# A change to a kernel

A Trainium2 kernel in raw Bass. Each change is traced through the code before it is run; then its result is given, and at the end why.

## The inputs

From the reference program:

~~~python
D_MODEL = 1024
BATCH = 1
SEQ = 256
DEPTH = 2
GRID_W = 64
CTX_LEN = 256
N_MIXERS = 4
ALPHA = (2 * DEPTH) ** 0.25
BETA = (8 * DEPTH) ** -0.25
LN_EPS = 1e-5
SHORT_CONV = 3
MOD_CHUNKS = 6
HY_ORDER = 2
HY_BANDS = 8
HY_EMB = 1 + 2 * HY_BANDS
HY_FILTER_W = 64
HY_TARGET = 1e-2
HY_FAST = 0.3
HY_SLOW = 1.5
RW_HEAD = 64
RW_HEADS = D_MODEL // RW_HEAD
RW_DECAY_LORA = 64
RW_AAA_LORA = 64
RW_GATE_LORA = 160
RW_GN_EPS = 64e-5
SSD_INNER = 2 * D_MODEL
SSD_HEAD = 64
SSD_HEADS = SSD_INNER // SSD_HEAD
SSD_STATE = 128
SSD_GROUPS = 4
SSD_CHUNK = 64
GDN_HEAD = 128
GDN_QK_HEADS = D_MODEL // GDN_HEAD
GDN_V_HEADS = 2 * GDN_QK_HEADS
GDN_CHUNK = 64
FFN_DENSE = 2816
N_EXPERTS = 8
TOP_K = 2
FFN_EXPERT = 3584
F32 = jnp.float32
kernel_name = 'hybrid_hyena_rwkv7_ssd_gdn_moe_trunk'
~~~

The reference program's inputs, by name, type and shape:

~~~text
x: float32 [1, 256, 1024]
c: float32 [1, 1024]
ctx: float32 [1, 256, 1024]
c_ctx: float32 [1024]
mod_w: float32 [2, 1024, 6144]
mod_b: float32 [2, 6144]
ln_g: float32 [2, 2, 1024]
ln_b: float32 [2, 2, 1024]
hy_w_in: float32 [1024, 3072]
hy_b_in: float32 [3072]
hy_conv_w: float32 [3, 3072]
hy_conv_b: float32 [3072]
hy_f_w1: float32 [17, 64]
hy_f_b1: float32 [64]
hy_f_w2: float32 [64, 64]
hy_f_b2: float32 [64]
hy_f_freq: float32 [2, 64]
hy_f_w3: float32 [64, 4096]
hy_decay: float32 [4, 1024]
hy_skip: float32 [2, 1024]
hy_w_out: float32 [1024, 1024]
hy_b_out: float32 [1024]
rw_mu: float32 [6, 1024]
rw_w_rkv: float32 [3, 1024, 1024]
rw_w0: float32 [2, 1024]
rw_w1: float32 [2, 1024, 64]
rw_w2: float32 [2, 64, 1024]
rw_a0: float32 [2, 1024]
rw_a1: float32 [2, 1024, 64]
rw_a2: float32 [2, 64, 1024]
rw_g1: float32 [1024, 160]
rw_g2: float32 [160, 1024]
rw_k_k: float32 [1024]
rw_k_a: float32 [1024]
rw_r_k: float32 [16, 64]
rw_lnx_g: float32 [1024]
rw_lnx_b: float32 [1024]
rw_w_out: float32 [1024, 1024]
ssd_w_in: float32 [1024, 5184]
ssd_conv_w: float32 [3, 3072]
ssd_conv_b: float32 [3072]
ssd_dt_bias: float32 [2, 32]
ssd_A_log: float32 [2, 32]
ssd_d_skip: float32 [32]
ssd_norm_g: float32 [2048]
ssd_w_out: float32 [2048, 1024]
gdn_w_in: float32 [1024, 6208]
gdn_conv_w: float32 [3, 4096]
gdn_dt_bias: float32 [2, 16]
gdn_A_log: float32 [2, 16]
gdn_norm_g: float32 [128]
gdn_w_out: float32 [2048, 1024]
ffn_w13: float32 [1, 1024, 5632]
ffn_w2: float32 [1, 2816, 1024]
moe_router: float32 [1, 1024, 8]
moe_w13: float32 [1, 8, 1024, 7168]
moe_w2: float32 [1, 8, 3584, 1024]
~~~

## The kernel

This version passes the check below. Parts that the changes do not touch are left out, as marked.

~~~python
from contextlib import ExitStack
import math
import numpy as np
import concourse.bass as bass
from concourse import mybir
F32 = mybir.dt.float32
F32R = mybir.dt.float32r
I32 = mybir.dt.int32
U32 = mybir.dt.uint32
ALU = mybir.AluOpType
ACT = mybir.ActivationFunctionType
AXX = mybir.AxisListType.X
P = 128
D = 1024
# ... lines 15 to 19 left out
ALPHA = (2 * DEPTH) ** 0.25
# ... lines 21 to 25 left out
FT = FFN // P
# ... lines 27 to 31 left out
N_EXP = 8
FE = 3584
EC = 4
EW = FE // EC
EH = EW // 2
EF = EW // P
SMALL = 64
PAIRS = N_EXP // 2
LEVELS = (2, 4, 8, 16)
HC = C // 2
# ... lines 42 to 48 left out
PIECES = 4
# ... lines 50 to 128 left out
def _pair_steps():
# ... lines 130 to 151 left out
    ahead_act += ["value_copy", "next_high", "query_copy", "gate"]
# ... lines 153 to 159 left out
def _expert_loads():
    loads = []
    for c in range(EC):
        loads += [("gate", c, 0), ("gate", c, 1), ("up", c, 0), ("up", c, 1)]
# ... lines 164 to 172 left out
def _expert_steps():
    def pieces(name, ns=range(PIECES)):
        return [f"{name}_{i}" for i in ns]
# ... lines 176 to 187 stand in the diff
        if c:
            ready = PIECES - (c == last)
            dve += pieces(f"low_down{c - 1}", range(ready)) + [f"h{c}"] + pieces(f"low_down{c - 1}", range(ready, PIECES))
    pe += [f"turned{last}"] + pieces(f"down{last - 1}", [3]) + ["gathered"] + pieces(f"down{last}")
    for names, kind in ((act, "high"), (dve, "low")):
        names += pieces(f"{kind}_down{last}", [0, 1]) + [f"hidden_{kind}{last}_0", f"{kind}_down{last}_2"]
        names += [f"hidden_{kind}{last}_1", f"{kind}_down{last}_3"]
    act += ["small_x"]
    dve += ["large_yield", "large_added"]
# ... lines 197 to 207 stand in the diff
def one(steps, name):
    names = STEPS[steps]
    assert names[PLACE[steps] % len(names)] == name, (steps, name, names[PLACE[steps] % len(names)])
# ... lines 211 to 214 left out
        self.eng, self.sem, self.n = eng, sem, 0
# ... lines 216 to 263 left out
def build(nc, a, out, consts):
    ctx = ExitStack()
    with ctx, nc.allow_non_contiguous_dma(reason="a few short columns"):
        sems = {}
        def sem(name):
            if name not in sems:
                sems[name] = ctx.enter_context(nc.semaphore(name))
            return sems[name]
        arena = ctx.enter_context(nc.sbuf_tensor("arena", [P, ARENA], F32))
        bank = [ctx.enter_context(nc.psum_tensor(f"bank{i}", [P, 512], F32)) for i in range(8)]
# ... lines 274 to 297 left out
        before, slot_no = common[:, 5 * P + N_EXP:6 * P + N_EXP], common[:, 6 * P + N_EXP:]
# ... lines 299 to 440 left out
        last = mark()
# ... lines 442 to 451 left out
        XTOK = sb(2, D)
# ... lines 453 to 472 left out
        stat = sb(2, 4)
        halves, whole = sb(2, 12), sb(2, 2)
# ... lines 475 to 496 left out
        small_hid = arena[:, mark() + EW:mark() + EW + EF * SMALL].rearrange("p (f t) -> p f t", t=SMALL)
# ... lines 498 to 500 left out
        rowg, rowb = (arena[:, high_at[3] + D * i:high_at[3] + D * i + D] for i in range(2))
# ... lines 502 to 557 left out
        def settle(eng):
            eng.sem_inc(sem("settled"), 1)
# ... lines 560 to 570 left out
        def step(eng, steps, name, item):
            eng.wait_ge(sem(steps), (item + 1) * len(STEPS[steps]) + STEPS[steps].index(name) + 1)
        def skip_to(eng, steps, name, item, done=None):
# ... lines 574 to 576 left out
            eng.sem_inc(sem(steps), names.index(name) - first)
# ... lines 578 to 584 left out
        def _(sp):
# ... lines 586 to 729 left out
            def load_large(couple, e, first=False):
                for q, (kind, c, half) in enumerate(LOADS):
                    kind0, c0, half0 = LOADS[(q - ERN) % len(LOADS)]
                    if q < ERN:
                        step(sp, "expert_products", f"small_{kind0}{c0}_{half0}", couple - 1)
                    else:
                        step(sp, "expert_products", f"{kind0}{c0}_{2 * half0 + 1}", couple)
# ... lines 737 to 739 left out
            def load_small(couple, e):
                for q, (kind, c, half) in enumerate(LOADS):
                    kind0, c0, half0 = LOADS[(q - ERN) % len(LOADS)]
                    if q < ERN:
                        step(sp, "expert_products", f"{kind0}{c0}_{2 * half0 + 1}", couple)
                    else:
                        step(sp, "expert_products", f"small_{kind0}{c0}_{half0}", couple)
                    load_expert(kind, c, half, q % ERN, e)
            with sp.Fori(0, n_passes) as p:
                load_large(p * PAIRS, 0, first=True)
                sp.wait_ge(sem("routed"), 3)
                for j in range(1, N_EXP):
                    e = sp.value_load(expert_at[0:1, j:j + 1], min_val=0, max_val=N_EXP - 1)
                    (load_small if j % 2 else load_large)(p * PAIRS + j // 2, e)
                sp.wait_ge(sem("routed"), 4)
                sp.reg_load(n_passes, passes[0:1, 0:1])
# ... lines 756 to 762 stand in the diff
        def _(pe):
            rg = Ring(pe, w_loaded)
            def wake(n):
# ... lines 766 to 811 left out
            def mod_turn(layer, first, last, b):
                picked = ident.rearrange("p (g r) -> p g r", r=32)[:, :, 0:2]
                for ch in range(first, last):
                    for h in range(2):
                        turned = pe.matmul(bank[b][:, 16 * ch + 8 * h:16 * ch + 8 * h + 8], mod_row(layer, ch)[:, h * P:(h + 1) * P],
                                           picked, start=True, stop=True)
                turned.then_inc(sem("mod_turned"), 1)
            def filters(u):
                n, half = divmod(u, 2)
                for tt in range(2):
                    if u >= 1:
                        pe.wait_ge(sem("filter_taken"), 2 * (u - 1) + tt + 1)
                    for j in range(2):
                        cs = slice((2 * n + j) * D + half * 512, (2 * n + j) * D + half * 512 + 512)
# ... lines 826 to 1029 left out
            for c in range(FT // 2):
# ... lines 1031 to 1033 left out
                for g in range(2):
                    for m in (4, 5, 6, 7, 0, 1, 2, 3) if c + g == 0 else range(KT):
# ... lines 1036 to 1039 left out
                        first, final = c + g == 0, c == FT // 2 - 1 and g == 1
# ... lines 1041 to 1059 left out
            pe.sem_inc(sem("pair_products"), len(STEPS["pair_products"]))
            pe.sem_inc(sem("ahead_products"), len(STEPS["ahead_products"]))
# ... lines 1062 to 1111 left out
            def ahead_decay_and_rate(j, d):
# ... lines 1113 to 1122 left out
                for s in range(2):
                    cs = slice(s * SEQ, s * SEQ + SEQ)
# ... lines 1125 to 1134 left out
            def ahead_values(j, tiles):
# ... lines 1136 to 1140 left out
                for k in tiles:
                    width = T if j and k < 2 else P
                    for t in range(T // width):
                        cs = slice(t * width, t * width + width)
# ... lines 1145 to 1150 left out
            def ahead_queries(j, tiles):
# ... lines 1152 to 1154 left out
                for k in tiles:
                    for t in range(SEQ // P):
                        cs = slice(t * P, t * P + P)
# ... lines 1158 to 1162 left out
            def ahead_gate(j):
# ... lines 1164 to 1166 left out
                for t in range(SEQ // P):
                    cs = slice(t * P, t * P + P)
                    mm(bank[6][:, cs], g2a, G1a[:, cs], start=True, stop=False)
                    last = mm(bank[6][:, cs], g2b[0:32, :], G1b[0:32, cs], start=False, stop=True)
                last.then_inc(sem("ahead_products"), one("ahead_products", "gate"))
            def level_first(h, count):
                pe.wait_ge(sem("level_ready"), count)
                settle(pe)
                for x in range(2 * NB):
                    for j in range(4):
                        q, cs = slice(HC * j, HC * j + HC), slice(HC * (j % 2), HC * (j % 2) + HC)
# ... lines 1178 to 1231 left out
            def pair(i, more):
# ... lines 1233 to 1311 left out
                for t in range(SEQ // P):
                    cs = slice(t * P, t * P + P)
# ... lines 1314 to 1425 left out
                for t in range(SEQ // P):
                    cs = slice(t * P, t * P + P)
# ... lines 1428 to 1434 left out
                for t in range(SEQ // P):
                    cs = slice(t * P, t * P + P)
# ... lines 1437 to 1461 left out
            pe.sem_inc(sem("expert_products"), len(STEPS["expert_products"]))
# ... lines 1463 to 1488 left out
            for tt in range(2):
# ... lines 1490 to 1492 left out
                if tt == 0:
                    last.then_inc(sem("tok_full"), 1)
                    pe.wait_ge(sem("logits_turned"), 1)
                    for t in range(2):
                        turned = pe.transpose(bank[5][:, t * N_EXP:(t + 1) * N_EXP], logit_t[0:N_EXP, t * P:(t + 1) * P],
                                              ident[0:N_EXP, 0:N_EXP])
                    turned.then_inc(sem("logits_full"), 1)
# ... lines 1500 to 1515 left out
            def gather(b0, n=P):
                for k in range(KT):
                    for tt in range(2):
                        last = pe.matmul(bank[b0 + k // 4][:, (k % 4) * P:(k % 4) * P + n],
                                         UTOK[:, tt, k * P:(k + 1) * P], pick[:, tt, 0:n], start=(tt == 0), stop=(tt == 1))
                return last
# ... lines 1522 to 1530 left out
            def hidden_products(kind, c, item):
                b0 = 0 if kind == "gate" else 2
                for n in range(PIECES):
# ... lines 1534 to 1543 left out
                    last.then_inc(sem("expert_products"), 1)
            def turn_hidden(c, item):
# ... lines 1546 to 1556 left out
                last.then_inc(sem("expert_products"), 1)
            def down_products(c, item, ns=range(PIECES)):
                for n in ns:
                    half, i_ = n // 2, n % 2
                    if i_ == 0 and c == EC - 1:
                        step(pe, "expert_vectors", f"hidden_low{c}_{half}", item)
                    elif n == 0:
                        step(pe, "expert_vectors", f"hidden_low{c}", item)
                    step(pe, "expert_vectors", f"low_down{c}_{n}", item)
# ... lines 1566 to 1569 left out
                            last = pe.matmul(bank[4 + i_][:, :], x[:, f, :], w_[:, f - 4 * half, :],
                                             start=(c == 0 and f == 0 and x is HTH and w_ is wh),
                                             stop=(c == EC - 1 and f == EF - 1 and x is HTL))
                    last.then_inc(sem("expert_products"), 1)
# ... lines 1574 to 1587 stand in the diff
                    else:
                        step(pe, "expert_copies", f"silu{c - 1}", couple)
                    hidden_products("gate", c, couple)
                    if c == 0:
                        step(pe, "expert_vectors", "small_added", couple)
                    else:
                        turn_hidden(c - 1, couple)
                    hidden_products("up", c, couple)
                    if c == EC - 1:
                        step(pe, "expert_copies", f"silu{c}", couple)
# ... lines 1598 to 1601 left out
                step(pe, "expert_vectors", "pick", couple)
                gather(0, SMALL).then_inc(sem("expert_products"), 1)
                down_products(EC - 1, couple)
            def landed(kind, c, half, couple):
# ... lines 1606 to 1608 left out
                settle(pe)
                return ering[q % ERN]
            def small_products(kind, c, couple):
                b = bank[(0 if kind == "gate" else 2) + c % 2]
                if kind == "gate" and c >= 2:
                    step(pe, "expert_copies", f"small_silu{c - 2}", couple)
                for half in range(2):
# ... lines 1616 to 1621 left out
                    last.then_inc(sem("expert_products"), 1)
            def small_turn(c, couple):
                step(pe, "expert_vectors", f"small_h{c}", couple)
                settle(pe)
                for f in range(4):
                    for v in range(2):
                        n = SMALL if f == 3 else P
                        at_ = (f * P, EH - f * P - n)[v]
                        out_rows = (slice(0, n), slice(P - n, P))[v]
                        place_ = bank[6 + v][out_rows, (f, 3 - f)[v] * SMALL:((f, 3 - f)[v] + 1) * SMALL]
                        if n == SMALL and v:
# ... lines 1633 to 1637 left out
                    last = pe.transpose(spare, pick[:, c, :], ident)
                if c == 2:
                    for tt in range(2):
# ... lines 1641 to 1649 stand in the diff
                        f = 4 * half + g
                        for v in range(2):
                            last = pe.matmul(bank[4][hd(v), :], small_hid[:, f, :], w[:, g, 512 * v:512 * v + 512],
                                             start=(c == 0 and f == 0), stop=(c == EC - 1 and f == EF - 1))
                    last.then_inc(sem("expert_products"), 1)
            def small(couple):
                step(pe, "expert_copies", "small_x", couple)
                for c in range(EC):
                    if c == 1:
                        step(pe, "expert_vectors", "large_added", couple)
                    small_products("gate", c, couple)
                    if c:
                        small_turn(c - 1, couple)
                    else:
                        step(pe, "expert_vectors", "large_yield", couple)
                        settle(pe)
# ... lines 1666 to 1675 stand in the diff
                    large(p * PAIRS + n)
                    small(p * PAIRS + n)
                pe.wait_ge(sem("routed"), 4)
                pe.reg_load(n_passes, passes[0:1, 0:1])
            for tt in range(2):
                for half in range(2):
                    pe.matmul(bank[2 * tt + half][:, :], ident, XTOK[:, tt, half * 512:half * 512 + 512], start=True, stop=False)
                if tt == 0:
                    pe.wait_ge(sem("last_yield"), 2)
# ... lines 1685 to 1688 left out
        def _(act):
# ... lines 1690 to 1791 left out
            def ln_root(n, width=T):
                act.wait_ge(sem("ln_var"), n)
                link(act.activation(std[:, 0:width], bank[ln_banks(n)[1]][:, 0:width], ACT.Ln, bias=eps[:, 0:1]))
                act.activation(rstd[:, 0:width], std[:, 0:width], ACT.Exp, scale=-0.5).then_inc(sem("ln_rstd"), 1)
            for m in range(24):
# ... lines 1797 to 1799 left out
                act.activation(pad[m % 2][:, :, 1:SEQ + 1], bank[m % 4][:, :].rearrange("p (s t) -> p s t", s=2),
                               ACT.Identity, bias=col("hy_b_in", m)).then_inc(sem("proj_taken"), 1)
# ... lines 1802 to 1826 left out
            def scale_x(k):
# ... lines 1828 to 1830 left out
                for s in range(2):
                    last = act.activation(XT[:, k, seg[s]], b[:, seg[s]], ACT.Identity,
                                          bias=per_stream(gate_bias, k, s), scale=float(ALPHA))
# ... lines 1834 to 1861 left out
            for j in range(4):
# ... lines 1863 to 1865 left out
                for k in (2 * j, 2 * j + 1):
                    for s in range(2):
                        act.activation(UH[k // 4][:, k % 4, seg[s]], XT[:, k, seg[s]], ACT.Identity,
                                       bias=per_stream(fold_shift[0], k, s), scale=per_stream(fold_scale[0], k, s))
                for k in (2 * j, 2 * j + 1):
                    last = act.activation(UT[:, k, seg[0]], XT[:, k, seg[0]], ACT.Identity,
                                          bias=per_stream(fold_shift[0], k, 0), scale=per_stream(fold_scale[0], k, 0))
# ... lines 1873 to 1878 left out
            def gate(f):
# ... lines 1880 to 1894 left out
            def kept(dst, j, k, s=None):
                scale = mu_rest[:, j * KT + k:j * KT + k + 1]
# ... lines 1897 to 1901 left out
            for j in range(4):
                act.wait_ge(sem("ln_scaled"), 8 + 2 * j + 2)
                for k in (2 * j, 2 * j + 1):
                    for s in range(2):
                        last = act.activation(UP[:, k, s, 1:SEQ + 1], XT[:, k, seg[s]], ACT.Identity,
                                              bias=per_stream(fold_shift[1], k, s), scale=per_stream(fold_scale[1], k, s))
# ... lines 1908 to 1954 left out
            def ahead_exps(j):
                step(act, "ahead_copies", "key_log", j)
                act.activation(KS, KS, ACT.Exp, scale=-0.5).then_inc(sem("ahead_copies"), one("ahead_copies", "key_norm"))
# ... lines 1958 to 1977 left out
            def ahead_gate(j):
                step(act, "ahead_products", "gate", j)
                act.copy(Gn, bank[6][:, 0:SEQ]).then_inc(sem("ahead_copies"), one("ahead_copies", "gate"))
            def pair(i, more):
# ... lines 1982 to 2051 left out
                act.activation(YS, YS, ACT.Exp, scale=-0.5).then_inc(sem("pair_copies"), one("pair_copies", "norm"))
# ... lines 2053 to 2055 left out
            act.sem_inc(sem("pair_copies"), len(STEPS["pair_copies"]))
            act.sem_inc(sem("ahead_copies"), len(STEPS["ahead_copies"]))
# ... lines 2058 to 2083 left out
            for k in range(KT):
                act.wait_ge(sem("ln_scaled"), 16 + k + 1)
                act.activation(UT[:, k, seg[1]], XT[:, k, seg[1]], ACT.Identity, bias=mod_b[:, k:k + 1],
                               scale=mod_g[:, k:k + 1]).then_inc(sem("u_ready"), 1)
            for tt in range(2):
                act.wait_ge(sem("tok_full"), tt + 1)
                for h in range(2):
                    act.copy(UTOK[:, tt, h * 512:h * 512 + 512], bank[(6, 7, 2, 3)[2 * tt + h]][:, :])\
                        .then_inc(sem("tok_taken"), 1)
            act.wait_ge(sem("routed"), 2)
            act.activation(w12[:, :, 1:2], w12[:, :, 0:1], ACT.Exp).then_inc(sem("tok_taken"), 1)
            for tt in range(2):
                act.wait_ge(sem("tok_full"), 3 + tt)
                for h in range(2):
                    act.activation(XTOK[:, tt, h * 512:h * 512 + 512], bank[6 * tt + h][:, :], ACT.Copy, scale=float(ALPHA))\
                        .then_inc(sem("tok_taken"), 1)
# ... lines 2100 to 2103 left out
            def hidden_high(c, item, parts=range(2)):
                step(act, "expert_products", f"turned{c}", item)
                if c < 2:
                    act.copy(pickT[:, c, :], bank[7][:, 3 * P:4 * P])
                for g in parts:
                    n = (4, EF - 4)[g]
                    if c == EC - 1 and g:
                        step(act, "expert_products", f"down{c - 1}_{PIECES - 1}", item)
                    last = act.copy(HTH[:, 4 * g:4 * g + n, :].rearrange("p a b -> p (a b)"), bank[6 + g][:, 0:n * P])
                last.then_inc(sem("expert_copies"), 1)
            def high_digits(kind, c, item, ns=range(PIECES)):
                for n in ns:
# ... lines 2116 to 2120 left out
                    step(act, "expert_products", f"{kind0}{c0}_{2 * half0 + n % 2}", item - (1 if q < PIECES // 2 else 0))
                    act.copy(high_piece(kind, n), piece(kind, ering[q % ERN], n // 2, n % 2))\
                        .then_inc(sem("expert_copies"), 1)
            def large(couple):
# ... lines 2125 to 2132 stand in the diff
                    step(act, "expert_products", f"gate{c}_{PIECES - 1}", couple)
                    if c == 0:
                        step(act, "expert_vectors", f"small_h{EC - 1}", couple - 1)
                    else:
                        step(act, "expert_vectors", f"h{c - 1}", couple)
                    for v in range(2):
                        last = act.activation(sil2[:, v * EH:v * EH + EH], bank[v][:, 0:EH], ACT.Silu)
                    last.then_inc(sem("expert_copies"), 1)
# ... lines 2141 to 2148 left out
            def small_hidden(c, couple):
                step(act, "expert_products", f"small_turned{c}", couple)
                if c < 2:
# ... lines 2152 to 2160 stand in the diff
                    last = act.copy(small_x[:, 4 * g:4 * g + 4, :], bank[g][:, :].rearrange("p (k t) -> p k t", t=P)[:, :, 0:SMALL])
                last.then_inc(sem("expert_copies"), 1)
                for c in range(EC):
                    step(act, "expert_products", f"small_gate{c}_1", couple)
                    step(act, "expert_vectors", f"small_h{c - 1}" if c else f"h{EC - 1}", couple)
                    act.activation(sil2[:, 0:EH], bank[c % 2][:, 0:EH], ACT.Silu).then_inc(sem("expert_copies"), 1)
                    if c:
                        small_hidden(c - 1, couple)
                small_hidden(EC - 1, couple)
            act.sem_inc(sem("expert_copies"), len(STEPS["expert_copies"]))
            n_passes = act.alloc_register("n_passes")
            with act.Fori(0, n_passes) as p:
                with act.Fori(0, PAIRS) as n:
                    large(p * PAIRS + n)
                    small(p * PAIRS + n)
                act.wait_ge(sem("routed"), 4)
                act.reg_load(n_passes, passes[0:1, 0:1])
            act.activation(eps[:, 4:5], eps[:, 0:1], ACT.Sqrt)
# ... lines 2179 to 2184 stand in the diff
                cs = slice(u % 2 * 512, u % 2 * 512 + 512)
                if u >= 2:
                    pool.wait_ge(sem("spectrum_full"), 4 * (u - 1))
                for tt in range(2):
                    pool.wait_ge(sem("taps"), 2 * u + tt + 1)
                    pool.tensor_tensor(kcs[:, 0, tt, cs], pr[2 * tt], pr[2 * tt + 1], ALU.add).then_inc(sem("pool_taps"), 1)
                    pool.tensor_tensor(kcs[:, 1, tt, cs], pr[2 * tt], pr[2 * tt + 1], ALU.subtract)\
# ... lines 2192 to 2253 left out
            pool.sem_inc(sem("pair_finish"), len(STEPS["pair_finish"]))
            pool.sem_inc(sem("pair_pool"), len(STEPS["pair_pool"]) - 2)
            pool.sem_inc(sem("ahead_pool"), len(STEPS["ahead_pool"]))
# ... lines 2257 to 2291 left out
                last = pool.tensor_scalar(by_second[:, tt, :], second[:, tt, :], w12[:, tt, 3:4], 0.0, ALU.mult, ALU.add)
            row_step(last)
            row_step(pool.tensor_tensor(comb, comb, by_second, ALU.add))
# ... lines 2295 to 2300 stand in the diff
            link(dve.memset(eps[:, 0:1], LN_EPS))
            link(dve.memset(eps[:, 1:2], RW_GN_EPS))
            link(dve.memset(eps[:, 2:3], 1e-6))
# ... lines 2304 to 2321 left out
            def taps(u):
                n, half = divmod(u, 2)
                for tt in range(2):
# ... lines 2325 to 2339 left out
                    dve.sem_inc(sem("taps"), 1)
                    dve.sem_inc(sem("filter_taken"), 1)
# ... lines 2342 to 2350 left out
            def modulation(layer, first, last, b):
                tile, at, n = ROWS[f"mod_b{layer}"]
                bias = vec[:, tile * P + at:tile * P + at + n]
# ... lines 2354 to 2365 left out
            def fold(n, layer, first):
                scale = modv[layer][:, (first + 1) * KT:(first + 2) * KT, :]
# ... lines 2368 to 2375 left out
            def residual(n, layer, gate, b0, banks):
                for m in range(KT):
# ... lines 2378 to 2386 left out
                    if n == 1 and m == 5:
                        lower(0, 0)
                        dve.sem_inc(sem("hidden_taken"), 2)
                        dve.sem_inc(sem("sil_free"), 2)
# ... lines 2391 to 2467 left out
            def gap_modulation(stage):
                tile, at, n = ROWS["mod_b1"]
                bias = vec[:, tile * P + at:tile * P + at + n]
                dve.wait_ge(sem("gap_turned"), stage + 1)
                turned = turned_gap[stage].rearrange("p (c h g s) -> p c g h s", c=2, h=2, g=4)
# ... lines 2473 to 2481 left out
            def products(g):
                n, half = g // 4, g // 2 % 2
                cs = slice(half * 512, half * 512 + 512)
                for f in range(2):
# ... lines 2486 to 2493 left out
                    dve.sem_inc(sem("bins_mult"), 1)
# ... lines 2495 to 2498 left out
                    dve.sem_inc(sem("bins_mult"), 1)
                    dve.sem_inc(sem("bins_taken"), 1)
# ... lines 2501 to 2558 left out
            def hid(f, j):
# ... lines 2560 to 2563 left out
                dve.sem_inc(sem("hidden_taken"), 1)
                dve.sem_inc(sem("sil_free"), 1)
# ... lines 2566 to 2614 left out
            dve.sem_inc(sem("pair_done"), 1)
# ... lines 2616 to 2676 left out
            def pair(i, more):
                def first_join(h):
# ... lines 2679 to 2688 left out
                    dve.sem_inc(sem("level_turned"), 1)
# ... lines 2690 to 2782 left out
            dve.sem_inc(sem("pair_vectors"), len(STEPS["pair_vectors"]))
            dve.sem_inc(sem("ahead_vectors"), len(STEPS["ahead_vectors"]))
# ... lines 2785 to 2800 left out
            dve.sem_inc(sem("pair_done"), 1)
# ... lines 2802 to 2848 left out
            dve.sem_inc(sem("routed"), 1)
            dve.tensor_tensor(w12[:, :, 0:1], mx[:, :, 1:2], mx[:, :, 0:1], ALU.subtract).then_inc(sem("routed"), 1)
            dve.memset(slot_share, 0.0)
            dve.wait_ge(sem("tok_taken"), 5)
# ... lines 2853 to 2859 left out
            def choose(item, numbers):
                for tt in range(2):
                    last = dve.tensor_scalar(pick[:, tt, :], numbers, slots[:, tt, bass.ds(item, 1)], None, ALU.is_equal)
                return last
# ... lines 2864 to 2869 left out
            def low_digits(kind, c, item, ns=range(PIECES)):
                for n in ns:
                    s = LOADS.index((kind, c, n // 2)) % ERN
                    step(dve, "expert_copies", f"high_{kind}{c}_{n}", item)
                    dve.tensor_tensor(piece(kind, low[s], n // 2, n % 2), piece(kind, ering[s], n // 2, n % 2),
                                      high_piece(kind, n).bitcast(F32), ALU.subtract)\
                        .then_inc(sem("expert_vectors"), 1)
            def hidden(c, item):
                step(dve, "expert_products", f"up{c}_{PIECES - 1}", item)
                step(dve, "expert_copies", f"silu{c}", item)
# ... lines 2880 to 2882 left out
                last.then_inc(sem("expert_vectors"), 1)
            def hidden_low(c, item, parts=range(2)):
                step(dve, "expert_copies", f"hidden_high{c}" + (f"_{parts[0]}" if c == EC - 1 else ""), item)
                for g in parts:
                    n = (4, EF - 4)[g]
                    last = dve.tensor_tensor(HTL[:, 4 * g:4 * g + n, :].rearrange("p a b -> p (a b)"),
                                             bank[6 + g][:, 0:n * P],
# ... lines 2890 to 2896 stand in the diff
            link(dve.tensor_tensor(above, key.unsqueeze(1).to_broadcast([P, N_EXP, N_EXP]),
                                   key.unsqueeze(2).to_broadcast([P, N_EXP, N_EXP]), ALU.is_gt))
            link(dve.tensor_reduce(rank, above, AXX, ALU.add))
# ... lines 2900 to 2907 left out
            dve.tensor_scalar(passes, most, 1.0, None, ALU.add).then_inc(sem("routed"), 1)
            dve.scalar_tensor_tensor(out=second, in0=place, scalar=0.0, in1=hot, op0=ALU.is_gt, op1=ALU.subtract)\
                .then_inc(sem("routed"), 1)
# ... lines 2911 to 2917 stand in the diff
            def added(banks):
                for tt in range(2):
                    for half in range(2):
                        o = XTOK[:, tt, half * 512:half * 512 + 512]
                        last = dve.tensor_tensor(o, o, bank[banks[2 * tt + half]][:, :], ALU.add)
                last.then_inc(sem("expert_vectors"), 1)
            def yield_small():
                for half in range(2):
                    last = dve.scalar_tensor_tensor(out=small_rows[hd(half), :], in0=bank[4][hd(half), :],
                                                    scalar=slot_share[hd(half), 0:1],
                                                    in1=rowG[hd(half), half * 512:half * 512 + 512],
                                                    op0=ALU.mult, op1=ALU.mult)
                return last
            def yield_large():
                for half in range(2):
                    cs = slice(half * 512, half * 512 + 512)
                    last = dve.scalar_tensor_tensor(out=large_rows[:, cs], in0=bank[4 + half][:, :], scalar=slot_share[:, 0:1],
# ... lines 2935 to 2943 stand in the diff
                        step(dve, "expert_copies", "xg_high", couple)
                        gathered_low().then_inc(sem("expert_vectors"), 1)
                    low_digits("gate", c, couple, range(1, PIECES))
                    if c == 0:
                        step(dve, "expert_products", "small_combined", couple)
                        step(dve, "expert_vectors", "xg_low", couple)
# ... lines 2950 to 2952 left out
                    low_digits("up", c, couple)
                    if c:
                        hidden_low(c - 1, couple)
                        if c == EC - 1:
                            step(dve, "expert_products", f"turned{c - 1}", couple)
                            dve.tensor_copy(slot_share[:, 0:1], bank[7][:, bass.ds(3 * P + item, 1)])
                            choose(item + 1, small_no).then_inc(sem("expert_vectors"), 1)
# ... lines 2960 to 2968 left out
            def small(couple, item):
                step(dve, "expert_products", f"down{EC - 1}_{PIECES - 1}", couple)
                step(dve, "expert_vectors", f"low_down{EC - 1}_{PIECES - 1}", couple)
                yield_large().then_inc(sem("expert_vectors"), 1)
                step(dve, "expert_products", "large_combined", couple)
                step(dve, "expert_vectors", "large_yield", couple)
                added((6, 7, 1, 3))
                for c in range(EC):
                    if c == EC - 1:
                        step(dve, "expert_copies", f"small_hidden{c - 1}", couple)
                        dve.tensor_copy(slot_share[:, 0:1], bank[7][:, bass.ds(3 * P + item, 1)])
                        choose(item + 1, slot_no).then_inc(sem("expert_vectors"), 1)
                    step(dve, "expert_products", f"small_up{c}_1", couple)
# ... lines 2982 to 2987 stand in the diff
                    small(p * PAIRS + n, p * N_EXP + 2 * n + 1)
# ... lines 2989 to 2997 stand in the diff
                    dve.wait_ge(sem("rows_full"), 2 * tt + half + 1)
                    last = dve.bn_stats(out=halves[:, tt, 6 * half:6 * half + 6], in_=bank[2 * tt + half][:, :])
# ... lines 3000 to 3005 stand in the diff
                                                    scalar=whole[:, tt, 0:1], in1=rowg[:, cs], op0=ALU.subtract, op1=ALU.mult)
                dve.wait_ge(sem("fin_std"), tt + 1)
# ... lines 3008 to 3014 stand in the diff
        "rw_k_k", "rw_k_a", "rw_r_k", "rw_lnx_g", "rw_lnx_b", "rw_w_out", "ffn_w13", "ffn_w2", "moe_router",
        "moe_w13", "moe_w2"]
def kernel(**inputs):
# ... lines 3018 to 3033 left out
~~~

## The check

Each version is built for the chip and then run in the instruction-level simulator with its race detector on. The run must end, and the outputs must be finite and agree with the reference within bounds. A version can fail by a data race, a semaphore race, a deadlock, NaN or inf, wrong values, a read of memory that it has not written, or a refusal by the build. The simulator fills memory that was never written with NaN and refuses most reads of bytes that still belong to an earlier tile. The race detector takes semaphore waits and drains, with what follows from them, as order. Queue order serves between TensorE's matmuls and transposes, except in the row-tile case below; on another engine it does not order a compute instruction's write after an earlier compute instruction's read, whatever the distance. It also counts as data races, when nothing orders them, two engines on one PSUM bank and 32-partition quadrant, reads included; two matmuls from different row tiles of one tiling mode into one bank and quadrant; and two Pool instructions in which different Q7 cores both read or both write the same 16 partitions, the cores being counted from each operand's start partition. A wait on an engine's compute instruction covers its earlier compute instructions. Most reads of SBUF or PSUM bytes last written under another tensor's name are refused, padding included.

## Change 1, to the kernel above

~~~diff
--- before.py
+++ after.py
@@ -176,12 +176,12 @@
     pe, act, dve = [], [], []
     last = EC - 1
     for c in range(EC):
-        pe += ["small_combined"] * (c == 0) + pieces(f"gate{c}") + [f"turned{c - 1}"] * (c > 0) + pieces(f"up{c}")
+        pe += ["large_gathered", "small_combined"] * (c == 0) + pieces(f"gate{c}") + [f"turned{c - 1}"] * (c > 0) + pieces(f"up{c}")
         pe += pieces(f"down{c - 1}", range(PIECES - (c == last))) * (c > 0)
         act += [f"high_gate{c}_0"] + ["xg_high"] * (c == 0) + pieces(f"high_gate{c}", range(1, PIECES))
         act += pieces(f"high_up{c}") + [f"silu{c}"]
         act += ([f"hidden_high{c - 1}"] + pieces(f"high_down{c - 1}")) * (c > 0)
-        dve += ["small_yield"] * (c == 0) + [f"low_gate{c}_0"] + ["xg_low"] * (c == 0)
+        dve += [f"low_gate{c}_0"] + ["xg_low"] * (c == 0)
         dve += pieces(f"low_gate{c}", range(1, PIECES)) + ["small_added"] * (c == 0)
         dve += ["h0"] * (c == 1) + pieces(f"low_up{c}")
         dve += [f"hidden_low{c - 1}"] * (c > 0) + ["pick"] * (c == last)
@@ -197,11 +197,12 @@
     for c in range(EC):
         pe += pieces(f"small_gate{c}", range(2)) + [f"small_turned{c - 1}" if c else "large_combined"]
         pe += pieces(f"small_up{c}", range(2))
-        pe += pieces(f"small_down{c - 1}", range(2)) * (c > 0)
+        pe += pieces(f"small_down{c - 1}", range(2 - (c == last))) * (c > 0)
         act += [f"small_silu{c}"] + [f"small_hidden{c - 1}"] * (c > 0)
         dve += ["small_pick"] * (c == last) + [f"small_h{c}"]
-    pe += [f"small_turned{last}", "small_gathered"] + pieces(f"small_down{last}", range(2))
-    act += [f"small_hidden{last}"]
+    pe += [f"small_turned{last}", f"small_down{last - 1}_1"] + pieces(f"small_down{last}", range(2))
+    act += [f"small_hidden{last}_0", f"small_hidden{last}_1"]
+    dve += ["small_yield"]
     return dict(expert_products=pe, expert_copies=act, expert_vectors=dve)
 STEPS = dict(**_expert_steps(), **_pair_steps())
 PLACE = {name: 0 for name in STEPS}
@@ -756,7 +757,7 @@
             for name, row in (("ln_g", rowg), ("ln_b", rowb)):
                 load("ld_last_rows", row, a[name][1, 1:2, :].partition_broadcast(P))
             for tt in range(2):
-                sp.wait_ge(sem("final"), tt + 1)
+                sp.wait_ge(sem(f"final{tt}"), 2 - tt)
                 sp.dma_start(out[0, tt * P:(tt + 1) * P, :], XTOK[:, tt, :]).then_inc(sem("stored"), 16)
             sp.wait_ge(sem("stored"), 32)
         @block.tensor
@@ -1574,14 +1575,14 @@
             pe.wait_ge(sem("tok_taken"), 2)
             turn_y(1, (6, 7))
             pe.wait_ge(sem("tok_taken"), 7)
-            pe.wait_ge(sem("first_expert"), 1)
-            gather(0).then_inc(sem("first_expert"), 1)
             n_passes = pe.alloc_register("n_passes")
-            pe.wait_ge(sem("tok_taken"), 9)
             def large(couple):
                 for c in range(EC):
                     if c == 0:
-                        step(pe, "expert_vectors", "small_yield", couple)
+                        step(pe, "expert_vectors", "small_pick", couple - 1)
+                        settle(pe)
+                        gather(0).then_inc(sem("expert_products"), 1)
+                        step(pe, "expert_vectors", "small_yield", couple - 1)
                         settle(pe)
                         combine((6, 7, 2, 3), of_small).then_inc(sem("expert_products"), 1)
                         step(pe, "expert_vectors", "xg_low", couple)
@@ -1641,9 +1642,12 @@
                         last = pe.matmul(spare[:, 0:2 * N_EXP + 1], pick[:, tt, :], shares[:, tt, :],
                                          start=(tt == 0), stop=(tt == 1))
                 last.then_inc(sem("expert_products"), 1)
-            def small_down(c, couple):
-                step(pe, "expert_copies", f"small_hidden{c}", couple)
-                for half in range(2):
+            def small_down(c, couple, halves_=range(2)):
+                for half in halves_:
+                    if c == EC - 1:
+                        step(pe, "expert_copies", f"small_hidden{c}_{half}", couple)
+                    elif half == 0:
+                        step(pe, "expert_copies", f"small_hidden{c}", couple)
                     n = down_tiles(half)
                     w = landed("down", c, half, couple)[:, 0:n * D].rearrange("p (k n) -> p k n", n=D)
                     for g in range(n):
@@ -1666,10 +1670,9 @@
                         combine((6, 7, 1, 3), of_large).then_inc(sem("expert_products"), 1)
                     small_products("up", c, couple)
                     if c:
-                        small_down(c - 1, couple)
+                        small_down(c - 1, couple, range(2 - (c == EC - 1)))
                 small_turn(EC - 1, couple)
-                step(pe, "expert_vectors", "small_pick", couple)
-                gather(0).then_inc(sem("expert_products"), 1)
+                small_down(EC - 2, couple, [1])
                 small_down(EC - 1, couple)
             with pe.Fori(0, n_passes) as p:
                 with pe.Fori(0, PAIRS) as n:
@@ -2125,8 +2128,7 @@
                 for c in range(EC):
                     high_digits("gate", c, couple, [0])
                     if c == 0:
-                        act.wait_ge(sem("first_expert"), 2)
-                        step(act, "expert_products", "small_gathered", couple - 1)
+                        step(act, "expert_products", "large_gathered", couple)
                         copy_gathered().then_inc(sem("expert_copies"), 1)
                     high_digits("gate", c, couple, range(1, PIECES))
                     high_digits("up", c, couple)
@@ -2152,9 +2154,13 @@
                     act.copy(pickT[:, c, :], bank[7][:, 3 * P:4 * P])
                 low_part, high_part = bank[6][:, 0:4 * SMALL], bank[7][:, 0:4 * SMALL]
                 act.copy(small_hid[:, 0:3, :].rearrange("p f t -> p (f t)"), low_part[:, 0:3 * SMALL])
-                act.copy(small_hid[:, 4:7, :].rearrange("p f t -> p (f t)"), high_part[:, SMALL:4 * SMALL])
                 act.copy(small_hid[0:SMALL, 3, :], low_part[0:SMALL, 3 * SMALL:4 * SMALL])
-                act.copy(small_hid[SMALL:P, 3, :], high_part[SMALL:P, 0:SMALL]).then_inc(sem("expert_copies"), 1)
+                last = act.copy(small_hid[SMALL:P, 3, :], high_part[SMALL:P, 0:SMALL])
+                if c == EC - 1:
+                    last.then_inc(sem("expert_copies"), 1)
+                    step(act, "expert_products", f"small_down{c - 1}_1", couple)
+                act.copy(small_hid[:, 4:7, :].rearrange("p f t -> p (f t)"), high_part[:, SMALL:4 * SMALL])\
+                    .then_inc(sem("expert_copies"), 1)
             def small(couple):
                 step(act, "expert_products", "gathered", couple)
                 for g in range(2):
@@ -2179,6 +2185,11 @@
             for tt in range(2):
                 act.wait_ge(sem("fin_var"), tt + 1)
                 act.activation(stat[:, tt, 2:3], whole[:, tt, 1:2], ACT.Sqrt, bias=eps[:, 0:1]).then_inc(sem("fin_std"), 1)
+                if tt == 0:
+                    act.wait_ge(sem("fin_shift"), 1)
+                    for half in range(2):
+                        act.activation(XTOK[:, 0, half * 512:half * 512 + 512], bank[half][:, :], ACT.Identity,
+                                       bias=stat[:, 0, 0:1], scale=stat[:, 0, 3:4]).then_inc(sem("fin_scaled"), 1)
         @block.gpsimd
         def _(pool):
             for u in range(4):
@@ -2295,6 +2306,14 @@
             for q in range(2):
                 last = pool.tensor_copy(shares[:, :, q * N_EXP:(q + 1) * N_EXP], comb)
             last.then_inc(sem("routed"), 1)
+            pool.wait_ge(sem("ld_last_rows"), 32)
+            for half in range(2):
+                cs = slice(half * 512, half * 512 + 512)
+                pool.wait_ge(sem("fin_scaled"), half + 1)
+                pool.tensor_tensor(XTOK[:, 0, cs], XTOK[:, 0, cs], rowg[:, cs], ALU.mult).then_inc(sem("fin_gain"), 1)
+                pool.wait_ge(sem("fin_gain"), half + 1)
+                last = pool.tensor_tensor(XTOK[:, 0, cs], XTOK[:, 0, cs], rowb[:, cs], ALU.add)
+                last.then_inc(sem("final0"), 1)
         @block.vector
         def _(dve):
             link = Chain(dve, sem("dve_chain"))
@@ -2890,7 +2909,7 @@
                                              HTH[:, 4 * g:4 * g + n, :].bitcast(F32).rearrange("p a b -> p (a b)"),
                                              ALU.subtract)
                 last.then_inc(sem("expert_vectors"), 1)
-            choose(0, slot_no).then_inc(sem("first_expert"), 1)
+            choose(0, slot_no).then_inc(sem("expert_vectors"), len(STEPS["expert_vectors"]))
             dve.tensor_copy(facts[:, 5, :], expert_no)
             dve.tensor_copy(counts0, bank[5][:, 32:40])
             link(dve.scalar_tensor_tensor(out=key, in0=bank[5][:, 32:40], scalar=float(N_EXP), in1=tie, op0=ALU.mult, op1=ALU.add))
@@ -2911,7 +2930,6 @@
             dve.tensor_scalar(slots[:, :, 0:N_EXP], place, 1.0, None, ALU.subtract)
             link(dve.tensor_tensor(slots[:, :, N_EXP:2 * N_EXP], place, capacity_1.unsqueeze(1).to_broadcast([P, 2, N_EXP]),
                                    ALU.subtract))
-            dve.sem_inc(sem("expert_vectors"), len(STEPS["expert_vectors"]))
             dve.wait_ge(sem("row_taken"), 2)
             dve.wait_ge(sem("tok_taken"), 9)
             n_passes = dve.alloc_register("n_passes")
@@ -2935,9 +2953,6 @@
                                                     in1=rowG[:, cs], op0=ALU.mult, op1=ALU.mult)
                 return last
             def large(couple, item):
-                step(dve, "expert_products", f"small_down{EC - 1}_1", couple - 1)
-                step(dve, "expert_vectors", f"small_h{EC - 1}", couple - 1)
-                yield_small().then_inc(sem("expert_vectors"), 1)
                 for c in range(EC):
                     low_digits("gate", c, couple, [0])
                     if c == 0:
@@ -2982,6 +2997,9 @@
                     step(dve, "expert_copies", f"small_silu{c}", couple)
                     dve.tensor_tensor(HTOK[:, 0:EH], sil2[:, 0:EH], bank[2 + c % 2][:, 0:EH], ALU.mult)\
                         .then_inc(sem("expert_vectors"), 1)
+                step(dve, "expert_products", f"small_down{EC - 1}_1", couple)
+                step(dve, "expert_vectors", f"small_h{EC - 1}", couple)
+                yield_small().then_inc(sem("expert_vectors"), 1)
             with dve.Fori(0, n_passes) as p:
                 with dve.Fori(0, PAIRS) as n:
                     large(p * PAIRS + n, p * N_EXP + 2 * n)
@@ -2989,9 +3007,8 @@
                 dve.wait_ge(sem("routed"), 4)
                 dve.reg_load(n_passes, passes[0:1, 0:1])
             passes_made = dve.value_load(passes[0:1, 0:1], min_val=1, max_val=2)
-            step(dve, "expert_products", f"small_down{EC - 1}_1", passes_made * PAIRS - 1)
-            step(dve, "expert_vectors", f"small_h{EC - 1}", passes_made * PAIRS - 1)
-            yield_small().then_inc(sem("last_yield"), 2)
+            step(dve, "expert_vectors", "small_yield", passes_made * PAIRS - 1)
+            dve.sem_inc(sem("last_yield"), 2)
             dve.wait_ge(sem("ld_last_rows"), 32)
             for tt in range(2):
                 for half in range(2):
@@ -3000,6 +3017,12 @@
                 link(last)
                 dve.bn_aggr(out=whole[:, tt, :], in_=halves[:, tt, :]).then_inc(sem("fin_var"), 1)
                 dve.wait_ge(sem("fin_var"), tt + 1)
+                if tt == 0:
+                    dve.wait_ge(sem("fin_std"), 1)
+                    link(dve.reciprocal(stat[:, 0, 3:4], stat[:, 0, 2:3]))
+                    dve.scalar_tensor_tensor(out=stat[:, 0, 0:1], in0=whole[:, 0, 0:1], scalar=-1.0, in1=stat[:, 0, 3:4],
+                                             op0=ALU.mult, op1=ALU.mult).then_inc(sem("fin_shift"), 1)
+                    continue
                 for half in range(2):
                     cs = slice(half * 512, half * 512 + 512)
                     last = dve.scalar_tensor_tensor(out=XTOK[:, tt, cs], in0=bank[2 * tt + half][:, :],
@@ -3008,7 +3031,7 @@
                 link(last)
                 link(dve.reciprocal(stat[:, tt, 3:4], stat[:, tt, 2:3]))
                 dve.scalar_tensor_tensor(out=XTOK[:, tt, :], in0=XTOK[:, tt, :], scalar=stat[:, tt, 3:4], in1=rowb,
-                                         op0=ALU.mult, op1=ALU.add).then_inc(sem("final"), 1)
+                                         op0=ALU.mult, op1=ALU.add).then_inc(sem("final1"), 1)
 _INS = ["x", "c", "ctx", "c_ctx", "mod_w", "mod_b", "ln_g", "ln_b", "hy_w_in", "hy_b_in", "hy_conv_w", "hy_conv_b",
         "hy_f_w1", "hy_f_b1", "hy_f_w2", "hy_f_b2", "hy_f_freq", "hy_f_w3", "hy_decay", "hy_skip", "hy_w_out",
         "hy_b_out", "rw_mu", "rw_w_rkv", "rw_w0", "rw_w1", "rw_w2", "rw_a0", "rw_a1", "rw_a2", "rw_g1", "rw_g2",
~~~

### Trace

1. The hunks, in order.
   - STEPS: `large_gathered` joins the pe list, `small_yield` moves to the end of dve, `small_down2_1` moves after `small_turned3`, and `small_hidden3` splits into `_0` and `_1`.
   - SP: the stores wait on `final0` (2) and `final1` (1).
   - PE prologue: the `first_expert` handshake, the early gather and `wait_ge(tok_taken, 9)` go. `large` gathers into banks 0 and 1, then combines into 6, 7, 2, 3.
   - PE small: `small_down` gets a halves argument, and the gather at the end goes.
   - ACT: `xg_high` waits on `large_gathered`. The copies in `small_hidden` are reordered. The final scaling of XTOK[:, 0] from banks 0 and 1 is added.
   - Pool: final gain and shift of XTOK[:, 0] with rowg and rowb.
   - DVE: `choose(0)` now increments `expert_vectors` by the whole list length, and the later `sem_inc` goes. `yield_small` moves to the end of `small`. The tail changes.

2. Step names against instructions.
   - PE at c=3 of small issues gate3_0, gate3_1, turned2, up3_0, up3_1, down2_0, turned3, down2_1, down3_0, down3_1. The list has the same order.
   - PE large starts gather, combine, gate0. The list has `large_gathered`, `small_combined`, gate0.
   - DVE large starts low_gate0_0, xg_low, and small ends with h3, small_yield. Both match.
   - ACT ends with two increments for `small_hidden3_0` and `_1`. The counts agree.

3. Can ACT overwrite small_hid too soon at c=3? The `_0` copies touch f = 0..3. They wait on `small_turned3`, which follows `small_down2_0` on PE, the reader of f = 0..3. The 4:7 copy waits on `step(act, "expert_products", f"small_down{c - 1}_1", couple)`. For c = 0..2 the previous small_down is complete before the turn that ACT waits on. Closed. PE reads half 0 of tile 3 only after `_0` and half 1 only after `_1`, so no read comes ahead of its copy.

4. Bank 4 and slot_share. `yield_small` now waits on `small_down3_1` and `small_h3` of its own couple. The next large's down products write bank 4 after PE has waited on `small_yield` of couple-1. In a middle trip, couple 2, that threshold is 2·len + len, the last increment of couple 1. The next large overwrites slot_share at c=3, after DVE's own wait on `xg_low`, which lies past small_yield. Closed.

5. Gather in the middle trips. Banks 0 and 1 were last read by ACT for small_silu2 and small_silu3. DVE's small_h3 waited on silu3, and PE waited on small_h3 in `small_turn`. The pick tile is complete at `small_pick`, and DVE's next choice follows turned2 of the next large. Closed.

6. First trip, couple 0, couple-1 = -1. The thresholds are index+1 for `small_pick` and len for `small_yield`. Both are met by the single increment on `choose(0, slot_no).then_inc(sem("expert_vectors"), len(...))`. That gives pick its producer, with no deadlock. This increment stands before the printed `dve.wait_ge(sem("tok_taken"), 9)` on DVE, and the wait printed ahead of it is `tok_taken` 5.

7. What are banks 6 and 7 doing then? The increments of `tok_taken` are four for UTOK, one for the Exp on w12, and four for XTOK: 9 in all. XTOK is copied from `bank[6 * tt + h]`, which is banks 0 and 1 as increments 6 and 7, and banks 6 and 7 as increments 8 and 9. PE fills banks 6 and 7 with `turn_y(1, (6, 7))` and then waits only for `tok_taken` 7. That covers banks 0 and 1, so gather(0) is safe.

8. Does anything hold `combine((6, 7, 2, 3), of_small)` until 9? Between it and the wait for 7 stand the `small_pick` wait, a settle, the gather, the `small_yield` wait and another settle. `settle` only raises `settled` for the issuing engine. Both expert_vectors waits are met by choose(0), which is not ordered after ACT's last two copies. The removed line was `pe.wait_ge(sem("tok_taken"), 9)`. The wait on xg_low would bring in a later ACT copy, but it stands after the combine. So PE may write bank 6 or 7 while ACT still reads it. The Trainium skill's PSUM page says that two engines on one bank and quadrant at once raise a collision and are not arbitrated. The body of `combine` is not printed. The printed calls put its guards outside it.

9. What does the first combine read? Before, `yield_small` ran first in couple 0 with slot_share zero and wrote all of small_rows as zeros. Now no printed write of small_rows precedes the first combine. Whether an omitted line clears it or of_small is not shown. With of_small clear and the rows finite the sum would still be zero. Otherwise stale rows could be added. This is a second, less certain fault.

10. The tail on tt=0. bn_aggr raises fin_var, ACT raises fin_std, and DVE's linked reciprocal precedes the shift `-mean * rstd`, which raises fin_shift. ACT then reads banks 0 and 1 as `scale*x+bias`, which is the normalised value. DVE's bn_stats of those banks are complete by fin_var, and PE's by rows_full. Pool waits on fin_scaled 1 and 2, on the rows at 32, and on its own fin_gain before each add. All its operands are SBUF. SP waits for both final0 increments. DVE works on XTOK[:, 1] and final1. Closed.

11. `last_yield`: DVE waits for small_yield of the last couple, whose count is the end of the list, and then increments by 2. PE's small_rows read follows it. Closed.

12. Weighing. The loops and the tail hold. The uncovered access is the first combine writing banks 6 and 7 against ACT's copies of XTOK[:, 1], present on the path into the first couple whatever the timing. It outranks the small_rows question, which rests on omitted initialisation. The forecast is a data race on a PSUM bank.

Verdict before the run: it fails with a data race (chance of passing: 11 in 100).

### Result

The version failed with a data race.

~~~text
RaceCondition: Single-core race (core 0)
READ(arena) without proper synchronization with prior op WRITE(arena) which is DVE instruction #1203, but this READ is only synchronized with DVE instructions through #1196.
Prior Instruction I-17915 : DVE TensorTensor wait:S[dve_chain]>=173 out=[dt.float32@arena_set+43640:[[53000, 128], [1, 384]]] in=[dt.float32@arena_set+8166:[[53000, 128], [8, 6], [0, 8], [1, 8]], dt.float32@arena_set+8914:[[53000, 128], [0, 6], [1, 64]]] op=AluOpType.mult  update:S[dve_chain]++1
Current Instruction I-11879 :  PE Matmult out=[dt.float32@bank6_set:[[512, 128], [1, 512]]] in=[dt.float32@arena_set+43640:[[53000, 64], [1, 512]], dt.float32@arena_set+8554:[[53000, 64], [1, 128]]] start_tensor_calc=True stop_tensor_calc=True tile_size=(64, 128) tile_position=(0, 0) 
~~~

## Trying a fix

Step 9 saw that no printed write of small_rows precedes the first combine, but ranked it second. The message shows more. PE's Matmult into bank6 reads 64 rows at arena+43640, ordered behind DVE only through #1196; DVE #1203, a multiply of 384 columns, writes the same bytes. Its six-by-eight operand is likely facts, so the bytes are likely scratch of the ranking. `facts[:, 5, :]` is filled after `choose(0, slot_no)`, whose changed increment releases `small_pick` and `small_yield` of couple -1 at once. The deleted first `yield_small()` used to rewrite these rows after the ranking and after `tok_taken` 9. A repair must supply that initial yield and release PE from it. Putting the whole increment on it also holds ACT's waits of couple -1 behind the ranking, and closes step 8's gap.

~~~diff
--- before.py
+++ after.py
@@ -2910,5 +2910,5 @@
                                              ALU.subtract)
                 last.then_inc(sem("expert_vectors"), 1)
-            choose(0, slot_no).then_inc(sem("expert_vectors"), len(STEPS["expert_vectors"]))
+            choose(0, slot_no)
             dve.tensor_copy(facts[:, 5, :], expert_no)
             dve.tensor_copy(counts0, bank[5][:, 32:40])
@@ -3001,4 +3001,6 @@
                 step(dve, "expert_vectors", f"small_h{EC - 1}", couple)
                 yield_small().then_inc(sem("expert_vectors"), 1)
+            step(dve, "expert_products", f"small_down{EC - 1}_1", -1)
+            yield_small().then_inc(sem("expert_vectors"), len(STEPS["expert_vectors"]))
             with dve.Fori(0, n_passes) as p:
                 with dve.Fori(0, PAIRS) as n:
~~~

The initial yield follows the ranking and `tok_taken` 9, multiplies by the zeroed slot_share, and its completion covers `choose(0)`. Both PE waits of couple -1 then order gather and combine after it. The count is still one list length. PE's `sem_inc` meets the added wait, so no cycle appears in the printed lines. The remaining risks are an omitted prologue wait on `expert_vectors`, bytes shared with small_rows late in `small`, and the new tail. Chance of passing: 77 in 100.

The patched version passed the check.

The run confirms that the new order ends the race and that the rest of the change passes the check, though not on a chip. It orders more than the fault needs: the first gather, which reads no `small_rows`, now also waits for the ranking and `tok_taken` 9. "A repair must supply that initial yield" is too strong. The message asks only for order; whether the zeros matter rests on left-out lines. Which scratch was written was also guessed.

## Why change 1 failed

A bulk increment that stands in for a first trip promises everything up to its count, but covers no more than what its engine did and had waited for before it. `small_yield` is now the last name, so only the full length meets PE's wait for it in couple 0. `small_pick` needs less, and `choose(0)` alone earns that. The full length on `choose(0)` stands before DVE #1203, which has still to write bytes that the first combine reads.

Before the change, the first `yield_small` stood on DVE's queue after the ranking and after its `row_taken` and `tok_taken` waits, and PE itself waited for `tok_taken` 9.

On a chip the engines run independently, so the early read is possible. Whether its values matter depends on `of_small`, not printed. The same early release also lets PE write bank 6 or 7 while ACT reads it, which the Trainium skill's PSUM page calls a hardware error.

The trace in hindsight. Step 8 decided it: both `expert_vectors` waits are met by `choose(0)`. It applied this only to ACT's copies from banks 6 and 7, not to DVE's later SBUF writes, which the message names. Step 12 is false in "The uncovered access is the first combine writing banks 6 and 7": the reported pair is a DVE write and a PE read of SBUF. The PSUM pair is a second fault by the printed lines, not run separately; the patched version closes it, because its increment stands after `tok_taken` 9. Step 9 looked at the right operand, likely, but asked about initial values rather than writes still to come. The patched version writes those rows before the first combine, so its pass does not tell whether the initial values alone would have done harm. Steps 8 and 9 leaned on the unprinted body of `combine` and an unprinted initialisation.

To carry over. When a step moves to the end of a list and a bulk pre-loop increment stands in for its first trip, check everything the old first-trip instruction came after on its queue, SBUF scratch writes as well as PSUM readers, against the place of the new increment.
